# A change to a kernel

A Trainium2 kernel in raw Bass. Each change is traced through the code before it is run; then its result is given, and at the end why.

## The inputs

From the reference program:

~~~python
D_MODEL = 1024
BATCH = 1
SEQ = 256
DEPTH = 1
HEAD_DIM = 128
N_HEADS_MOBA = 8
N_HEADS_GDN = 8
MOBA_WIDTH = N_HEADS_MOBA * HEAD_DIM
GDN_WIDTH = N_HEADS_GDN * HEAD_DIM
MOBA_BLOCK = 256
MOBA_TOPK = 3
MOBA_Q_CHUNK = 32
GDN_CHUNK = 64
CONV_WIDTH = 4
ROPE_THETA = 10000.0
D_FF = -(-8 * D_MODEL // (3 * 256)) * 256
PLE_DIM = 256
EPS = 1e-6
IN_SIZES = (MOBA_WIDTH, MOBA_WIDTH, MOBA_WIDTH, 3 * GDN_WIDTH, GDN_WIDTH,
            N_HEADS_GDN, N_HEADS_GDN, D_MODEL, D_MODEL)
IN_SPLITS = tuple(int(s) for s in np.cumsum(IN_SIZES)[:-1])
IN_WIDTH = int(sum(IN_SIZES))
MEM_LEN = 256
DA_HEADS = 4
DA_QK_DIM = 64
DA_V_DIM = 2 * DA_QK_DIM
DA_WIDTH = DA_HEADS * DA_V_DIM
QK_WIDTH = DA_HEADS * 2 * DA_QK_DIM
POOL_WINDOWS = (2, 4, 8, 16)
POOL_GROUPS = len(POOL_WINDOWS)
POOL_WIDTH = D_MODEL - DA_WIDTH
POOL_GROUP_DIM = POOL_WIDTH // POOL_GROUPS
MIX_WIDTH = DA_WIDTH + POOL_WIDTH
IN_WIDTH_2 = 2 * QK_WIDTH + DA_WIDTH + POOL_WIDTH
ROPE_THETA_2 = 500000.0
def setup_inputs(seed=0):
    out = dict(first_inputs(seed))
    for name, value in second_inputs(seed + 1).items():
        if name != "x":
            out[name + "_2"] = value
    return out
def setup_inputs(seed=0):
    import zlib
    import numpy as np
    out = dict(_drawn_inputs(seed))
    spreads = {}
    factors = {'g_mix_pre_2': 4.329,
     'lambda_q1_2': 8.0,
     'lambda_k1_2': 4.389,
     'lambda_q2_2': 3.741,
     'lambda_k2_2': 2.784,
     'g_subln_2': 8.0,
     'g_mix_post_2': 5.521,
     'g_x_pre_2': 6.352,
     'g_mem_2': 4.304,
     'g_x_post_2': 19.439,
     'g_ffn_pre_2': 12.866,
     'g_ffn_post_2': 31.523}
    for name, (base, spread) in spreads.items():
        noise = np.random.default_rng([zlib.crc32(name.encode()), seed]).standard_normal(out[name].shape)
        drawn = base * np.exp(spread * noise) if base else spread * noise
        out[name] = __import__('jax').numpy.asarray(drawn.astype(out[name].dtype))
    for name, factor in factors.items():
        out[name] = (out[name] * factor).astype(out[name].dtype)
    return out
~~~

## The kernel

This version passes the check below. Parts that the changes do not touch are left out, as marked.

~~~python
from contextlib import ExitStack
import numpy as np
import concourse.bass as bass
from concourse import mybir
F32 = mybir.dt.float32
F32R = mybir.dt.float32r
I32 = mybir.dt.int32
ALU = mybir.AluOpType
ACT = mybir.ActivationFunctionType
AX = mybir.AxisListType
P = 128
SEQ = 256
# ... lines 13 to 16 left out
GH = 4
# ... lines 18 to 24 left out
HALF = P // 2
LAM_INIT = 0.2
WINDOWS = (2, 4, 8, 16)
RAW, SPLIT = 4, 6
# ... lines 29 to 41 left out
    row, col = i[:, None], i[None, :]
# ... lines 43 to 68 left out
    def mark(self, *name):
        self.n += 1
        if name:
            self.names[name] = self.n
        return self.sem, 1
# ... lines 74 to 110 left out
    def columns(m, c0, n=512):
        per = UNIT // n
# ... lines 113 to 139 left out
    for step in SCHEDULE:
        if step in EMBEDDED:
# ... lines 142 to 147 left out
def build(nc, a, out, known):
# ... lines 149 to 154 left out
    for n, (step, j, _) in enumerate(UNITS):
# ... lines 156 to 175 left out
    with ctx:
# ... lines 177 to 179 left out
        at = [base]
# ... lines 181 to 202 left out
        TOKENS = [P, NT, GH, HD]
# ... lines 204 to 207 left out
        C = big("C", 24, [P, 3 * GH, SEQ])
# ... lines 209 to 213 left out
        T = big("T", 60, [P, NT, GH, HALF])
        Td = big("Td", 62, [P, NT, GH, HALF])
        TT = big("TT", 64, TOKENS)
        X = big("X", 68, [P, NT, GH, HALF])
# ... lines 218 to 226 left out
        AT = big("AT", 86, TOKENS)
# ... lines 228 to 231 left out
        S = big("S", 72, [P, GH, HD])
# ... lines 233 to 279 left out
        ident, tri, ones = square(0), square(1), square(2)
# ... lines 281 to 334 left out
        Q = [ctx.enter_context(nc.psum_tensor(f"Q{n}", [P, 512], F32)) for n in range(4)]
        diff_banks = [[Q[0], Q[1], Q[2]], [Q[3], L[0], L[2]]]
        tensor_done, scalar_done, vector_done = sem("tensor_done"), sem("scalar_done"), sem("vector_done")
# ... lines 338 to 340 left out
        PE = Done(tensor_done, known.get("pe"))
        AC = Done(scalar_done, known.get("act"))
# ... lines 343 to 348 left out
        def fed(step, units=None):
# ... lines 350 to 358 left out
        def conv_bank(gr, part, ct):
            if (gr, part) == (0, 0):
                return L[ct][:, 0:SEQ]
            pair = Q[2:4] if (gr, part) == (0, 1) else L[2 * (part % 2):2 * (part % 2) + 2]
            return pair[ct // 2][:, (ct % 2) * SEQ:(ct % 2 + 1) * SEQ]
        @block.sync
        def _(sp):
            for t in range(NT):
                sp.dma_start(x0[:, t, :], a["x"][0][t * P:(t + 1) * P, :]).then_inc(landed[f"x{t}"], 16)
            for n, (step, _, src) in enumerate(UNITS):
                if n >= RAW:
                    sp.wait_ge(w_lo_there, n - RAW + 1)
                dst = raw[:, n % RAW, :].rearrange("p (k n) -> p k n", k=src.shape[1])
                sp.dma_start(dst, src).then_inc(w_landed[n % RAW], 16)
# ... lines 373 to 397 left out
        def _(pe):
            mm, turn = nc.tensor.matmul, nc.tensor.transpose
# ... lines 400 to 431 left out
            def row_piece(step, j, t, c, sH, sL, k_tiles):
# ... lines 433 to 441 left out
                elif j == k_tiles - 1:
                    last.then_inc(*PE.mark(step, "bank", 2 * t + c))
# ... lines 444 to 513 left out
            def skewed_columns(first, second, first_banks, second_banks):
# ... lines 515 to 517 left out
                column_unit(first[0], first[1], first_banks, tiles=(0,))
                turn_half(source, 0, 1)
                column_unit(first[0], first[1] + 1, first_banks, tiles=(0,))
                bank_free(source, 0, 1)
                column_unit(second[0], second[1], second_banks, tiles=(0,))
                wait_low(source, 0, 1)
                for j in range(2, 4):
                    column_unit(first[0], first[1] + j, first_banks, tiles=(0,))
                turn_half(source, 1, 0)
                column_unit(second[0], second[1] + 1, second_banks, tiles=(0,))
                wait_low(source, 1, 0)
                bank_free(source, 1, 0)
                column_unit(first[0], first[1], first_banks, tiles=(1,))
                turn_half(source, 1, 1)
                column_unit(first[0], first[1] + 1, first_banks, tiles=(1,))
                bank_free(source, 1, 1)
                for j in range(2):
                    column_unit(second[0], second[1] + j, second_banks, tiles=(1,), used=0)
                wait_low(source, 1, 1)
                column_unit(first[0], first[1] + 2, first_banks, tiles=(1,))
                column_unit(first[0], first[1] + 3, first_banks, tiles=(1,), used=3)
# ... lines 539 to 564 left out
            def turn_tiles(step, src, tiles, ready):
                for j in tiles:
                    for t in range(NT):
                        pe.wait_ge(*ready(j, t))
                        for i in range(2):
                            last = turn(Q[j][:, i * SEQ + t * P:i * SEQ + (t + 1) * P],
                                        src[:, t, (2 * j + i) * P:(2 * j + i + 1) * P], ident)
                    last.then_inc(*PE.mark(step, "turned", j))
            def turn_half(source, t, half):
# ... lines 574 to 583 left out
                for i in range(4):
                    last = turn(Q[2 * t + half][:, i * P:(i + 1) * P], src[:, t, (4 * half + i) * P:(4 * half + i + 1) * P], ident)
                last.then_inc(*PE.mark(source, "turned", t, half))
            def wait_low(source, t, half):
                pe.wait_ge(*VE(source, "lo", t, half))
            def turn_embedding():
                pe.wait_ge(landed["p"], 16)
                pe.wait_ge(*VE(("mem",), "lo", 3))
                for i in range(2):
                    for t in range(NT):
                        last = turn(Q[3][:, i * SEQ + t * P:i * SEQ + (t + 1) * P], pt[:, t, i * P:(i + 1) * P], ident)
                last.then_inc(*PE.mark(("p",), "turned"))
# ... lines 596 to 606 left out
            def heads2(part):
                for pair in range(2):
                    b = 2 * part + pair
                    for i in range(2):
                        for t in range(NT):
                            hh = 2 * pair + i
                            last = turn(Q[b][:, i * SEQ + t * P:i * SEQ + (t + 1) * P],
                                        qk2[:, t, part, 2 * hh:2 * hh + 2, :].rearrange("p m d -> p (m d)"), ident)
                    last.then_inc(*PE.mark(("heads2",), "turned", b))
            def keys(step, banks, between=None):
                for pair in range(2):
                    if pair and between:
                        between()
                    for k in range(KD):
                        n0 = NUMBER[step, k // 2]
                        if pair == 0 and k % 2 == 0:
                            pe.wait_ge(w_lo_there, n0 + 1)
                        wH, wL = unit(n0, 2)
                        for ct in (pair, pair + 2):
                            bank = banks[ct // 2][:, (ct % 2) * SEQ:(ct % 2 + 1) * SEQ]
                            sH, sL = wH[:, k % 2, ct * P:(ct + 1) * P], wL[:, k % 2, ct * P:(ct + 1) * P]
                            mm(bank, sH, mH[:, k, :], start=k == 0, stop=False)
                            mm(bank, sH, mL[:, k, :], start=False, stop=False)
                            last = mm(bank, sL, mH[:, k, :], start=False, stop=k == KD - 1)
                        if pair == 1 and k % 2 == 1:
                            last.then_inc(w_used, 1)
            def turn_probs(j, bank):
                pe.wait_ge(*VE(("probs",), "probs", min(j, 1), GH - 1))
                for i in range(GH):
                    last = turn(bank[:, i * P:(i + 1) * P], pd[:, i, j * P:(j + 1) * P], ident)
                last.then_inc(*PE.mark(("probs",), "probs turned", j))
# ... lines 638 to 640 left out
            def cross_turn(t):
                for half in range(2):
# ... lines 643 to 645 left out
                    for i in range(4):
                        last = turn(Q[half][:, i * P:(i + 1) * P], cq[:, t, (4 * half + i) * P:(4 * half + i + 1) * P], ident)
                    last.then_inc(*PE.mark(("cross",), "turned", t, half))
            def cross_scores(t):
                step = ("cross",)
                for i in range(GH):
# ... lines 652 to 656 left out
                    bank = L[2 * t + i // 2][:, (i % 2) * SEQ:(i % 2 + 1) * SEQ]
                    for k in range(2):
                        last = mm(bank, cqT[:, 2 * i + k, t * P:(t + 1) * P], xkT[:, 2 * i + k, :], start=k == 0, stop=k == 1)
                    if i % 2:
                        last.then_inc(*PE.mark(step, "scores", t, i // 2))
            def cross_probs(t):
                step = ("cross",)
                for j in range(2):
# ... lines 665 to 667 left out
                    for i in range(GH):
                        last = turn(Q[2 * t + j][:, i * P:(i + 1) * P], cp[:, t, i, j * P:(j + 1) * P], ident)
                    last.then_inc(*PE.mark(step, "probs turned", t, j))
# ... lines 671 to 682 left out
            def conv(gr, part, inside_=None):
# ... lines 684 to 704 left out
                for pair in range(1 if late else 0, 2):
                    for k in range(KD):
                        if pair == 0 and k == 2 and inside_:
                            inside_()
                        if pair == 0 and k % 2 == 0:
                            pe.wait_ge(w_lo_there, n0 + k // 2 + 1)
                        wH, wL = unit(n0 + k // 2, 2)
                        for ct in (pair, pair + 2):
                            bank = conv_bank(gr, part, ct)
                            sH, sL = wH[:, k % 2, ct * P:(ct + 1) * P], wL[:, k % 2, ct * P:(ct + 1) * P]
                            mm(bank, sH, uH[:, k, :], start=k == 0, stop=False)
                            mm(bank, sH, uL[:, k, :], start=False, stop=False)
                            last = mm(bank, sL, uH[:, k, :], start=False, stop=k == KD - 1)
                        if pair == 1 and k % 2 == 1:
# ... lines 719 to 750 left out
            for step in SCHEDULE:
                kind = step[0]
                if kind == "u":
# ... lines 754 to 756 left out
                    pe.wait_ge(landed["ident"], 16)
                    pe.wait_ge(landed["cwr"], 16)
                    pe.wait_ge(landed["ln0"], 16)
                    turn(L[3][:, 0:n], cwr[0:n, :], ident[0:n, 0:n]).then_inc(*PE.mark(step, "taps"))
                    warm(5)
                    for t in range(NT):
                        for j in range(4):
                            pe.wait_ge(*(VE(step, "scaled", 1, j) if t == 1 and j < 2 else AC(step, "scaled", t, j // 2)))
                            for i in range(2):
                                last = turn(Q[j][:, i * SEQ + t * P:i * SEQ + (t + 1) * P], xn0[:, t, (2 * j + i) * P:(2 * j + i + 1) * P], ident)
                            if t == 1:
                                last.then_inc(*PE.mark(step, "turned", j))
                elif step in INSIDE:
                    continue
# ... lines 771 to 777 left out
                elif kind == "rates":
                    pe.wait_ge(*VE(("ba",), "turned"))
                    for t in range(NT):
                        last = turn(Q[1][:, t * 16:t * 16 + 16], baT[0:16, t * P:(t + 1) * P], ident[0:16, 0:16])
# ... lines 782 to 787 left out
                elif kind == "tok":
                    gr = step[1]
                    for part in range(3):
                        for t in range(NT):
# ... lines 792 to 799 left out
                            for i in range(GH):
                                last = turn(Q[b % 3][:, i * P:(i + 1) * P], C[:, part * GH + i, t * P:(t + 1) * P], ident)
                            last.then_inc(*PE.mark(step, "turned", part, t))
# ... lines 803 to 818 left out
                elif kind == "feat":
# ... lines 820 to 825 left out
                    for b, (what, t) in enumerate(lots):
# ... lines 827 to 831 left out
                        for i in range(GH):
                            last = turn(Q[b % 3][:, i * P:(i + 1) * P], src[what](t, i), ident)
                        last.then_inc(*PE.mark(step, "turned", b))
# ... lines 835 to 843 left out
                elif kind == "att":
                    gr = step[1]
                    for b in range(4):
                        part, pair = b // 2, b % 2
                        pe.wait_ge(*VE(("moba", gr, part), "rope", 1))
                        pe.wait_ge(*VE(("feat", gr), "attn", 1, 1))
                        for i in range(2):
                            for t in range(NT):
                                last = turn(Q[b][:, i * SEQ + t * P:i * SEQ + (t + 1) * P], mtok[:, part, t, 2 * pair + i, :], ident)
                        last.then_inc(*PE.mark(step, "turned", b))
# ... lines 854 to 864 left out
                    for b, j in enumerate((0, 1, 2)):
                        if b == 1:
                            fill(step, 3, (0,))
                        pe.wait_ge(*VE(step, "probs", 2 if b else 0))
                        for i in range(GH):
                            last = turn(Q[b][:, i * P:(i + 1) * P], pr[:, i, j * P:(j + 1) * P], ident)
                        last.then_inc(*PE.mark(step, "probs turned", b))
                    fill(step, 3, (1,))
                    pe.wait_ge(*AC(("moba", gr, 2), "v", 1))
                    pe.wait_ge(*AC(step, "probs", 2))
                    for i in range(GH):
                        bank = Q[3 if i < 2 else 0]
                        c0 = (i % 2) * SEQ
                        mm(bank[:, c0:c0 + SEQ], mtok[:, 2, 0, i, :], prT[:, i, 0:SEQ], start=True, stop=False)
                        last = mm(bank[:, c0 + P:c0 + SEQ], mtok[:, 2, 1, i, :], prT[:, i, SEQ:3 * P], start=False, stop=True)
                        if i % 2:
                            last.then_inc(*PE.mark(step, "out", i // 2))
                elif kind in ("proj_b", "w_out", "ple_gate", "xq", "xo"):
                    skewed_rows(step)
                elif kind == "inv":
                    gr = step[1]
                    fill(step, 0)
                    diagonal = [slice(0, HALF), slice(HALF, P)]
# ... lines 888 to 896 stand in the diff
                    for t in range(NT):
                        turn_blocks(Q[t], Td, t).then_inc(*PE.mark(step, "T0", t))
                    fill(step, 1)
                    for l in range(1, LEVELS):
                        A = [Q[2], Q[3], Q[0], Q[1]] if l % 2 else Q
                        top = l == LEVELS - 1
                        for t in range(NT):
                            pe.wait_ge(*(VE(step, "T", l - 1, t) if l > 1 else AC(step, "T", 0, t)))
                            for i in range(GH):
                                for b, d in enumerate(diagonal):
                                    if top and b == 0:
                                        continue
                                    k = diagonal[0] if top else d
                                    last = mm(tiles(A[t], i)[b], AT[k, t, i, d], T[k, t, i, :], start=True, stop=True)
                            last.then_inc(*PE.mark(step, "X", l, t))
                        if l > 1:
                            for t in range(NT):
                                turn_blocks(A[2 + t], T, t).then_inc(*PE.mark(step, "turned", l, t))
                        fill(step, l + 1, (0,) if l == LEVELS - 1 else None)
                        for t in range(NT):
                            pe.wait_ge(*VE(step, "X", l, t))
                            if l > 1:
                                pe.wait_ge(*AC(step, "TT", l, t))
                            for i in range(GH):
                                if top:
                                    d = diagonal[1]
                                    last = mm(tiles(A[t], i)[0], X[d, t, i, :], TT[d, t, i, d], start=True, stop=True)
                                else:
                                    for b, d in enumerate(diagonal):
                                        last = mm(tiles(A[t], i)[b], Td[d, t, i, :], X[d, t, i, :], start=True, stop=True)
                            last.then_inc(*PE.mark(step, "Y", l, t))
                elif kind == "scan":
                    gr = step[1]
                    iv = ("inv", gr)
                    fill(iv, LEVELS, (1,))
                    pe.wait_ge(*VE(iv, "TT", LEVELS - 1, 1))
                    for t in range(NT):
                        for i in range(GH):
                            last = mm(Q[t][:, i * P:(i + 1) * P], TT[:, t, i, :], tok[:, t, 2, i, :], start=True, stop=True)
                        last.then_inc(*PE.mark(step, "u", t))
                    for i in range(GH):
                        last = mm(Q[2][:, i * P:(i + 1) * P], kbe[:, i, :], TT[:, 1, i, :], start=True, stop=True)
                    last.then_inc(*PE.mark(step, "wT"))
                    pe.wait_ge(*AC(step, "u", 0))
                    for i in range(GH):
                        last = mm(Q[3][:, i * P:(i + 1) * P], kdec[:, i, :], vn[:, 0, i, :], start=True, stop=True)
                    last.then_inc(*PE.mark(step, "S"))
                    for i in range(GH):
                        last = mm(Q[0][:, i * P:(i + 1) * P], aT[:, 0, i, :], vn[:, 0, i, :], start=True, stop=True)
                    last.then_inc(*PE.mark(step, "o", 0))
                    pe.wait_ge(*AC(step, "S"))
                    for i in range(GH):
                        last = mm(Q[2][:, i * P:(i + 1) * P], wT[:, i, :], S[:, i, :], start=True, stop=True)
# ... lines 950 to 972 left out
                elif kind == "ffn":
# ... lines 974 to 978 left out
                    if c == 0:
                        skewed_columns((step, 0), (step, half), [L[0], L[2]], [L[1], L[3]])
                        continue
                    for j in range(half):
                        column_unit(step, j, [Q[0], Q[1]] if c == 1 else [L[0], L[2]], n)
                    if c > 0:
                        prev = ("ffn", blk, c - 1)
                        pe.wait_ge(*VE(prev, "hidden", 1))
                        for j in range(2):
                            for i in range(2):
                                for t in range(NT):
                                    last = turn(Q[2 * (c % 2) + j][:, i * SEQ + t * P:i * SEQ + (t + 1) * P],
                                                hm[:, t, (2 * j + i) * P:(2 * j + i + 1) * P], ident)
                            last.then_inc(*PE.mark(prev, "turned", j))
                    for j in range(half, 2 * half):
                        column_unit(step, j, [L[1], L[3]] if c < 5 else [Q[1], Q[0]], n)
                elif kind == "down":
# ... lines 996 to 999 left out
                    for k in range(KF - TAIL):
                        if k == 1:
                            pe.wait_ge(*VE(prev, "hidden", 1))
                            for i in range(2):
                                for t in range(NT):
                                    last = turn(Q[0][:, i * SEQ + t * P:i * SEQ + (t + 1) * P], hm[:, t, i * P:(i + 1) * P], ident)
                            last.then_inc(*PE.mark(prev, "turned", 0))
# ... lines 1007 to 1022 left out
                elif kind == "in2":
# ... lines 1024 to 1026 left out
                    elif c == 3:
# ... lines 1028 to 1032 left out
                        turn(Q[3][:, 0:4], psr[:, :], ident[0:4, 0:4]).then_inc(*PE.mark(("pool",), "scale"))
# ... lines 1034 to 1051 left out
                elif kind == "diff":
                    pe.wait_ge(*AC(("heads2",), "heads", 3))
                    banks = diff_banks
                    for i in range(GH):
                        for m in range(2):
                            d = slice(64 * m, 64 * m + 64)
# ... lines 1058 to 1061 left out
                    for i in range(GH):
                        for m in range(2):
                            d = slice(64 * m, 64 * m + 64)
# ... lines 1065 to 1086 left out
                elif kind == "dnorm":
                    for j in range(4):
                        column_unit(("xkv", 2), j, [Q[0], Q[3]], sH=mH, sL=mL)
                    for t in range(NT):
                        pe.wait_ge(*VE(step, "da", t * GH + GH - 1))
                        for i in range(GH):
                            last = turn(Q[1 + t][:, i * P:(i + 1) * P], da[:, t, i, :], ident)
                        last.then_inc(*PE.mark(step, "turned", t))
# ... lines 1095 to 1113 left out
        def _(act):
            made = [0]
            copy, actf = nc.scalar.copy, nc.scalar.activation
            def split_up_to(n):
                while made[0] < min(n, len(UNITS)):
# ... lines 1119 to 1130 left out
                    copy(halves[SLOT[u]][0], raw[:, u % RAW, :]).then_inc(w_hi_there, 1)
                    made[0] += 1
            def hi_wide(step, dst, tiles=range(4)):
                for j in tiles:
                    act.wait_ge(*PE(step, "turned", j))
                    copy(dst[:, 2 * j:2 * j + 2, :], Q[j][:].rearrange("p (k n) -> p k n", k=2)).then_inc(*AC.mark(step, "hi", j))
            def hi_half(step, t, half):
                act.wait_ge(*PE(step, "turned", t, half))
                copy(uH[:, 4 * half:4 * half + 4, t * P:(t + 1) * P], Q[2 * t + half][:].rearrange("p (k n) -> p k n", k=4)).then_inc(*AC.mark(step, "hi", t, half))
# ... lines 1140 to 1143 left out
            def keys_out(c, banks):
                step = ("xkv", c)
                act.wait_ge(*fed(step))
                for b in range(2):
                    copy(xkT[:, 4 * c + 2 * b:4 * c + 2 * b + 2, :], banks[b][:].rearrange("p (k n) -> p k n", k=2)).then_inc(*AC.mark(step, b))
            def values_out(c, banks):
                step = ("xkv", c)
                act.wait_ge(*fed(step))
                for t in range(NT):
                    copy(xv[:, t, (c - 2) * 512:(c - 1) * 512], banks[t][:]).then_inc(*AC.mark(step, t))
            def heads2(part):
                dst = dkT if part else dqT
                for pair in range(2):
                    b = 2 * part + pair
                    act.wait_ge(*PE(("heads2",), "turned", b))
                    actf(dst[:, 2 * pair:2 * pair + 2, :], Q[b][:].rearrange("p (h d) -> p h d", h=2), ACT.Copy,
                         scale=1.0 if part else 0.125).then_inc(*AC.mark(("heads2",), "heads", b))
            def cross_heads(t):
                act.wait_ge(*PE(("cross",), "turned", t, 1))
# ... lines 1163 to 1169 left out
            def cross_probs(t):
                for j in range(2):
                    act.wait_ge(*PE(("cross",), "probs turned", t, j))
                    copy(cpT[:, j, :, t * P:(t + 1) * P], Q[2 * t + j][:].rearrange("p (h d) -> p h d", h=GH)).then_inc(*AC.mark(("cross",), "probs", t, j))
            def cross_hi(t):
                for c in range(2):
                    act.wait_ge(*PE(("cross",), "out", t, c))
                    copy(uH[:, 4 * c:4 * c + 4, t * P:(t + 1) * P], Q[2 * t + c][:].rearrange("p (h d) -> p h d", h=4)).then_inc(*AC.mark(("cross",), "hi", t, c))
            def kept(what, t, c):
                act.wait_ge(*VE(("norm", what), "next", t, c))
                copy(h[:, t, c * 512:(c + 1) * 512], L[2 * t + c][:]).then_inc(*AC.mark(("norm", what), "kept", t, c))
# ... lines 1181 to 1183 left out
            def row_sum(what, b):
                t, c = b // 2, b % 2
                src_step = SOURCE[what]
                act.wait_ge(*(PE(src_step, "bank", b) if b < 3 else fed(src_step)))
                cc = slice(c * 512, (c + 1) * 512)
# ... lines 1189 to 1196 left out
            def load(name, dst, src, *waits, **how):
                for wt in waits:
                    act.wait_ge(*wt)
                act.dma_start(dst, src, **how).then_inc(landed[name], 16)
            def parameters(what):
                done = VE(("norm", what), "next", 1, 1)
                if what == "mix":
# ... lines 1204 to 1207 left out
                    for n, v_ in enumerate(("lambda_q1_2", "lambda_k1_2", "lambda_q2_2", "lambda_k2_2")):
# ... lines 1209 to 1225 left out
            load("ident", table[:, 0:P], a["table"][:, 0:P])
# ... lines 1227 to 1229 left out
            for step in SCHEDULE:
# ... lines 1231 to 1235 left out
                if kind == "u":
# ... lines 1237 to 1243 left out
                    for half in range(2):
                        cc = slice(half * 512, (half + 1) * 512)
# ... lines 1246 to 1249 left out
                    for j in (1, 3):
                        act.wait_ge(*PE(step, "turned", j))
# ... lines 1252 to 1282 left out
                elif kind == "tok":
                    def token_major(part, t):
                        act.wait_ge(*PE(step, "turned", part, t))
                        if part == 0 and t == 0 and step[1] == 1:
                            act.wait_ge(*PE(("scan", 0), "o", 1))
                        copy(tok[:, t, part, :, :], Q[(part * NT + t) % 3][:].rearrange("p (h d) -> p h d", h=GH)).then_inc(*AC.mark(step, "out", part, t))
# ... lines 1289 to 1310 left out
                elif kind == "moba":
                    _, gr, part = step
                    if part == 2:
# ... lines 1314 to 1316 left out
                        for t in range(NT):
                            copy(mtok[:, 2, t, :, :], L[2 + t][:].rearrange("p (h d) -> p h d", h=GH)).then_inc(*AC.mark(step, "v", t))
                elif kind == "feat":
# ... lines 1320 to 1322 left out
                    for b in range(7):
                        if b == 3:
                            fill(step, 1)
                        act.wait_ge(*PE(step, "turned", b))
                        copy(outs[b], Q[b % 3][:].rearrange("p (h d) -> p h d", h=GH)).then_inc(*AC.mark(step, "out", b))
                    fill(step, 2)
                    fill(step, 3)
                elif kind == "att":
                    gr = step[1]
                    outs = [qTa[:, 0:2, :], qTa[:, 2:4, :], kTa[:, 0:2, :], kTa[:, 2:4, :]]
                    for b in range(4):
                        act.wait_ge(*PE(step, "turned", b))
# ... lines 1335 to 1342 left out
                                p_, q_ = pr[:, i, P:3 * P], Q[1 + i // 2][:, (i % 2) * SEQ:(i % 2 + 1) * SEQ]
                            n_ = t * GH + i
                            act.wait_ge(*VE(step, "max", 1 + i // 2 if t else 0))
                            actf(p_, q_, ACT.Exp, bias=nm[:, n_:n_ + 1], accum_out=rs[:, n_:n_ + 1]).then_inc(*AC.mark(step, "exp", t, i))
                    for i in range(1, 4):
                        fill(step, i)
                    for b in range(3):
                        act.wait_ge(*PE(step, "probs turned", b))
                        copy(prT[:, :, b * P:(b + 1) * P], Q[b][:].rearrange("p (h d) -> p h d", h=GH)).then_inc(*AC.mark(step, "probs", b))
                    for b in range(2):
                        act.wait_ge(*PE(step, "out", b))
                        copy(yH[:, gr * GH + 2 * b:gr * GH + 2 * b + 2, :], Q[3 if b == 0 else 0][:].rearrange("p (h d) -> p h d", h=2)).then_inc(*AC.mark(step, "hi", b))
                elif kind in ("z", "ga", "gb"):
                    c = step[1]
                    act.wait_ge(*fed(step))
                    dst = {"z": z, "ga": gs, "gb": gsb}[kind]
                    fn = ACT.Silu if kind == "z" else ACT.Sigmoid
                    banks = {"z": ((0, 1), (2, 3)), "ga": ((0, 1), (0, 1)), "gb": ((2, 3), (0, 1))}[kind][c]
                    for t in range(NT):
                        last = actf(dst[:, t, c * 512:(c + 1) * 512], L[banks[t]][:], fn)
# ... lines 1363 to 1373 stand in the diff
                            for t in range(NT):
# ... lines 1375 to 1385 stand in the diff
                        act.wait_ge(*PE(step, "u", t))
                        copy(vn[:, t], Q[t][:].rearrange("p (h d) -> p h d", h=GH)).then_inc(*AC.mark(step, "u", t))
                    act.wait_ge(*PE(step, "wT"))
                    copy(wT[:], Q[2][:].rearrange("p (h d) -> p h d", h=GH)).then_inc(*AC.mark(step, "wT"))
                    act.wait_ge(*PE(step, "S"))
                    copy(S[:], Q[3][:].rearrange("p (h d) -> p h d", h=GH)).then_inc(*AC.mark(step, "S"))
                    gr = step[1]
                    for t in range(NT):
                        act.wait_ge(*PE(step, "o", t))
                        ot = Q[t][:].rearrange("p (h d) -> p h d", h=GH)
                        actf(sq[t][:], ot, ACT.Square).then_inc(*AC.mark(step, "sq", t))
                    if gr == 1:
                        load("mem", mem[:], tokens(a["mem_2"][0]), PE(("scan", 1), "o", 1), VE(("scan", 1), "sum", 1))
                        load("lnm", lnm[:], a["g_mem_2"].rearrange("(k p) -> p k", p=P), VE(("inv", 1), "TT", LEVELS - 1, 1),
                             allow_slow_non_contiguous=True)
                elif kind == "yb":
                    for i in range(KD):
                        if i >= 4:
                            hi_half(step, (i - 4) // 2, i % 2)
                        fill(step, i)
# ... lines 1406 to 1422 left out
                elif kind == "down":
                    prev = ("ffn", step[1], 5)
                    if step[1] == 1:
# ... lines 1426 to 1428 left out
                        for j in range(4):
                            act.wait_ge(*PE(("mem",), "turned", j))
# ... lines 1431 to 1435 left out
                        act.wait_ge(*PE(("p",), "turned"))
                        copy(pH[:], Q[3][:].rearrange("p (k n) -> p k n", k=2)).then_inc(*AC.mark(("p",), "hi"))
# ... lines 1438 to 1449 left out
                elif kind == "norm":
# ... lines 1451 to 1456 left out
                    if what == "ffn2":
# ... lines 1458 to 1460 left out
                        copy(hg[:, 0, 0:512], L[3][:]).then_inc(*AC.mark(("norm", what), "last"))
                        continue
# ... lines 1463 to 1491 left out
                elif kind == "ffn":
# ... lines 1493 to 1508 left out
                    for c_ in todo:
# ... lines 1510 to 1520 left out
                        for j in range(2 if c_ < 5 else 1):
                            act.wait_ge(*PE(prev, "turned", j))
                            bank = Q[2 * ((c_ + 1) % 2) + j]
                            copy(hH[:, 4 * c_ + 2 * j:4 * c_ + 2 * j + 2, :], bank[:].rearrange("p (k n) -> p k n", k=2)).then_inc(*AC.mark(prev, "hi", j))
                    split_up_to(FREED[consumed - 1] - 1)
                elif kind == "in2":
                    c = step[1]
                    def projected(t):
                        src = L[(0, 1, 1, 0)[c] + 2 * t][:]
                        if c < 2:
                            dst, src = qk2[:, t, c, :, :], src.rearrange("p (h d) -> p h d", h=2 * GH)
                        elif c == 2:
                            dst, src = v2[:, t, :, :], src.rearrange("p (h d) -> p h d", h=GH)
                        else:
                            dst = u2[:, t, :]
                        actf(dst, src, ACT.Copy, scale=rstd_h[:, t:t + 1]).then_inc(*AC.mark(step, t))
                    if c == 0:
                        split_past(step, 1)
                        for t in range(NT):
                            act.wait_ge(*VE(("next", "ple"), "rstd", t))
                            cc = slice(t * ROPE2, (t + 1) * ROPE2)
# ... lines 1542 to 1550 left out
                    else:
                        if c == 2:
                            split_past(step, 1)
                            heads2(1)
                            for b in range(2):
                                act.wait_ge(*PE(("pool",), "pooled", b))
                                copy(poolT[:, 2 * b:2 * b + 2, :], L[2 * b][:].rearrange("p (k n) -> p k n", k=2)).then_inc(*AC.mark(("pool",), "pooled", b))
# ... lines 1558 to 1583 left out
                elif kind == "xkv":
                    c = step[1]
                    if c == 1:
                        for b in range(3):
                            act.wait_ge(*PE(("probs",), "probs turned", b))
                            copy(pdT[:, :, b * P:(b + 1) * P], Q[3 if b == 1 else 0][:].rearrange("p (h d) -> p h d", h=GH)).then_inc(*AC.mark(("probs",), "probs", b))
# ... lines 1590 to 1604 left out
                elif kind == "dnorm":
                    split_past(("xkv", 2), 3)
                    for t in range(NT):
                        act.wait_ge(*PE(step, "turned", t))
                        copy(uH[:, 0:4, t * P:(t + 1) * P], Q[1 + t][:].rearrange("p (k n) -> p k n", k=4)).then_inc(*AC.mark(step, "hi", t))
                    values_out(2, [Q[0], Q[3]])
                    split_freed(("out2",), KD - TAIL - 1)
                elif kind == "xq":
                    split_freed(step, KD - TAIL - 1)
                    def queries(t, c):
                        act.wait_ge(*(PE(step, "bank", 2 * t + c) if 2 * t + c < 3 else fed(step)))
# ... lines 1616 to 1643 left out
        def _(dve):
# ... lines 1645 to 1662 left out
            def rsqrt(dst, src, *name, bank=None):
                n = src.shape[1]
                t_ = rt[:, 0:n]
                y = dst if bank is None else bank[:, 0:n]
                ts(y.bitcast(I32), src.bitcast(I32), -0.5, 1597463007.0, ALU.mult, ALU.add)
                for i in range(3):
                    stt(t_, src, -0.5, y, ALU.mult, ALU.mult)
                    tt(t_, t_, y, ALU.mult)
                    stt(dst if i == 2 else y, t_, 1.5, y, ALU.add, ALU.mult, *(name if i == 2 else ()))
            def rsqrt_one(dst, src, *name):
                y, t_, u_ = dst, rt[:, 0:1], rt[:, 1:2]
# ... lines 1674 to 1684 left out
            def lo_wide(step, dH, dL, tiles=range(4)):
                for j in tiles:
# ... lines 1687 to 1689 left out
            def heads(bank, n=GH):
                return bank[:].rearrange("p (h d) -> p h d", h=n)
# ... lines 1692 to 1714 left out
            def added(what, t, half):
                post, pre = RES[what]
                step = ("norm", what)
                b, cc = 2 * t + half, slice(half * 512, (half + 1) * 512)
# ... lines 1719 to 1727 left out
            def scaled(what, t, half):
                if RES[what][1]:
                    b, cc = 2 * t + half, slice(half * 512, (half + 1) * 512)
# ... lines 1731 to 1736 left out
            def roped(step, t):
                _, gr, part = step
                if t == 0:
                    dve.wait_ge(*fed(step))
                    if gr == 1 and part == 0:
                        dve.wait_ge(*PE(("att", 0), "turned", 3))
# ... lines 1743 to 1754 left out
            for step in SCHEDULE:
                kind = step[0]
                if kind == "u":
# ... lines 1758 to 1766 left out
                    for j in range(2):
                        cc = slice(j * SEQ, (j + 1) * SEQ)
                        vector_next(V.tensor_scalar(xn0[:, 1, cc], x0[:, 1, cc], rstd0[:, 1:2], None, ALU.mult), step, "scaled", 1, j)
                    for j in range(4):
                        if j % 2:
                            dve.wait_ge(*AC(step, "hi", 2 * j + 1))
                        else:
                            dve.wait_ge(*PE(step, "turned", j))
# ... lines 1775 to 1785 left out
                elif kind == "ba":
                    dve.wait_ge(*PE(step))
                    v(V.tensor_copy(baT[0:16, :], Q[0][0:16, 0:SEQ]), step, "turned")
                elif kind == "rates":
                    dve.wait_ge(*PE(step))
                    v(V.tensor_copy(ba, Q[1][:, 0:32]), step, "ba")
                    a_, b_ = Q[1][:, 32:48], Q[2][:, 0:16]
                    av = a_.rearrange("p (t n) -> p t n", t=NT)
# ... lines 1794 to 1804 left out
                elif kind == "conv":
# ... lines 1806 to 1809 left out
                    for ct in range(4):
# ... lines 1811 to 1813 left out
                        dst = C[:, part * GH + ct, :]
# ... lines 1815 to 1871 left out
                elif kind == "within":
# ... lines 1873 to 1875 left out
                    for t in range(NT):
                        dve.wait_ge(*AC(("decay", gr), "decay", t))
                        for pair in range(2):
                            dve.wait_ge(*PE(("feat", gr), "kk", t, pair))
# ... lines 1880 to 1888 left out
                elif kind == "att":
# ... lines 1890 to 1893 left out
                    for pair in range(2):
                        dve.wait_ge(*PE(step, "scores", 1 + pair))
# ... lines 1896 to 1913 left out
                elif kind == "inv":
                    gr = step[1]
                    def blocks(bank):
                        return bank[:, 0:GH * HALF].rearrange("p (h d) -> p h d", h=GH)
# ... lines 1918 to 1920 left out
                    for l in range(1, LEVELS):
                        A = [Q[2], Q[3]] if l % 2 else [Q[0], Q[1]]
                        for t in range(NT):
                            dve.wait_ge(*PE(step, "X", l, t))
# ... lines 1925 to 1927 left out
                                v(V.tensor_copy(X[upper, t], blocks(A[t])[upper]), step, "X", l, t)
# ... lines 1929 to 1951 left out
                elif kind == "proj_a":
                    dve.wait_ge(*AC(("ga", 1)))
                    for t in range(NT):
                        for c in range(2):
                            b = 2 * t + c
                            dve.wait_ge(*(PE(step, "bank", b) if b < 3 else fed(step)))
                            gt = gs[:, t, c * 512:(c + 1) * 512]
                            vector_next(V.tensor_tensor(gt, gt, L[2 * t + c][:], ALU.mult), step, "mul", 2 * t + c)
                elif kind == "proj_b":
                    dve.wait_ge(*AC(("gb", 1)))
                    def merged(t, c):
                        b = 2 * t + c
                        dve.wait_ge(*(PE(("proj_b",), "bank", b) if b < 3 else fed(("proj_b",))))
# ... lines 1965 to 2113 left out
                elif kind == "diff":
                    for m in range(2):
# ... lines 2116 to 2119 left out
                        for pair in range(2):
                            dve.wait_ge(*PE(step, "scores", m, 1 + pair))
# ... lines 2122 to 2151 left out
                elif kind == "cross":
                    def copy_heads(t):
                        dve.wait_ge(*PE(step, "turned", t, 0))
                        ts(cqT[:, 0:4, t * P:(t + 1) * P], heads(Q[0]), 1.0 / 16, None, ALU.mult, None, step, "heads", t)
                    def largest(t):
                        for pair in range(2):
                            dve.wait_ge(*PE(step, "scores", t, pair))
# ... lines 2159 to 2198 left out
~~~

## The check

Each version is built for the chip and then run in the instruction-level simulator with its race detector on. The run must end, and the outputs must be finite and agree with the reference within bounds. A version can fail by a data race, a semaphore race, a deadlock, NaN or inf, wrong values, a read of memory that it has not written, or a refusal by the build. The simulator fills memory that was never written with NaN and refuses most reads of bytes that still belong to an earlier tile. The race detector takes semaphore waits and drains, with what follows from them, as order. Queue order serves between TensorE's matmuls and transposes, except in the row-tile case below; on another engine it does not order a compute instruction's write after an earlier compute instruction's read, whatever the distance. It also counts as data races, when nothing orders them, two engines on one PSUM bank and 32-partition quadrant, reads included; two matmuls from different row tiles of one tiling mode into one bank and quadrant; and two Pool instructions in which different Q7 cores both read or both write the same 16 partitions, the cores being counted from each operand's start partition. A wait on an engine's compute instruction covers its earlier compute instructions. Most reads of SBUF or PSUM bytes last written under another tensor's name are refused, padding included.

## Change 1, to the kernel above

~~~diff
--- before.py
+++ after.py
@@ -888,9 +888,8 @@
                     def tiles(bank, i):
                         return [bank[d, i * HALF:(i + 1) * HALF] for d in diagonal]
                     def turn_blocks(bank, src, t):
-                        for i in range(GH):
-                            for b, d in enumerate(diagonal):
-                                last = mm(tiles(bank, i)[b], src[d, t, i, :], ident[d, d], start=True, stop=True)
+                        for pair in range(2):
+                            last = turn(bank[:, pair * P:(pair + 1) * P], src[:, t, 2 * pair:2 * pair + 2, :].rearrange("p h d -> p (h d)"), ident)
                         return last
                     pe.wait_ge(*VE(step, "Td"))
                     pe.wait_ge(*VE(("att", gr), "lo", 1))
@@ -1363,11 +1362,16 @@
                     last.then_inc(*AC.mark(step))
                 elif kind == "inv":
                     fill(step, 0)
-                    def blocks(bank):
-                        return bank[:, 0:GH * HALF].rearrange("p (h d) -> p h d", h=GH)
+                    diagonal = (slice(0, HALF), slice(HALF, P))
+                    def copy_blocks(dst, bank):
+                        for odd, a_ in enumerate(diagonal):
+                            turned = bank[a_, 0:GH * HALF].rearrange("p (h b d) -> p h b d", h=2, b=2)
+                            for b, d in enumerate(diagonal):
+                                last = copy(dst(d)[:, odd::2], turned[:, :, b, :])
+                        return last
                     for t in range(NT):
                         act.wait_ge(*PE(step, "T0", t))
-                        copy(T[:, t], blocks(Q[t])).then_inc(*AC.mark(step, "T", 0, t))
+                        copy_blocks(lambda d: T[d, t], Q[t]).then_inc(*AC.mark(step, "T", 0, t))
                     for l in range(1, LEVELS):
                         fill(step, l)
                         if l > 1:
@@ -1375,11 +1379,9 @@
                                 act.wait_ge(*PE(step, "turned", l, t))
                                 bank = Q[t] if l % 2 else Q[2 + t]
                                 if l < LEVELS - 1:
-                                    copy(Td[:, t], blocks(bank)).then_inc(*AC.mark(step, "TT", l, t))
+                                    copy_blocks(lambda d: Td[d, t], bank).then_inc(*AC.mark(step, "TT", l, t))
                                 else:
-                                    for d in (slice(0, HALF), slice(HALF, P)):
-                                        last = copy(TT[d, t, :, d], blocks(bank)[d])
-                                    last.then_inc(*AC.mark(step, "TT", l, t))
+                                    copy_blocks(lambda d: TT[d, t, :, d], bank).then_inc(*AC.mark(step, "TT", l, t))
                     fill(step, LEVELS)
                 elif kind == "scan":
                     for t in range(NT):
~~~

### Trace

**1. The hunks.**
- Hunk 1, PE `turn_blocks`: eight `mm` of 64×64 blocks against `ident[d, d]` become two `turn` of [128, 128] into `bank[:, pair * P:(pair + 1) * P]`. The source is `src[:, t, 2 * pair:2 * pair + 2, :]` of `Td` or `T`, the banks are `Q[t]` and `A[2 + t]`, and the marks are "T0" and "turned".
- Hunk 2, ACT: `blocks` is replaced by `copy_blocks`, four copies, first used from `Q[t]` into `T[d, t]` with mark ("T", 0, t).
- Hunk 3, ACT: `copy_blocks` writes `Td[d, t]` for middle levels and `TT[d, t, :, d]` for the top level, with mark ("TT", l, t).

**2. Old layout.** `mm(tiles(bank, i)[b], src[d, t, i, :], ident[d, d])` computes lhsT.T @ rhs. So bank[d_b row c, i·64 + r] = src[d_b row r, t, i, c]. After the copy, dst[d_b row c, t, i, r] = src[d_b row r, t, i, c]: each block is transposed and stays in its partition half b. This is the target.

**3. New layout in PSUM.** `T` and `Td` are [P, NT, GH, HALF], so heads 2·pair and 2·pair+1 lie next to each other. `(h d)` merges into 128 contiguous columns, f = odd·64 + c. The transpose gives bank[f, pair·128 + p] = in[p, f] with p = b·64 + r, that is bank[odd·64 + c, pair·128 + b·64 + r] = src[b·64 + r, t, 2·pair + odd, c]. Pair 0 fills columns 0–127 and pair 1 fills 128–255 on all 128 partitions, the same footprint as the old 4·64 = 256 columns.

**4. Does `copy_blocks` restore the target?** `turned = bank[a_, 0:256]` is split as h=2, b=2, d=64, so the column is h·128 + b·64 + r with h = pair. `dst(d)[:, odd::2]` selects heads odd and odd+2, which is 2h + odd.
- odd 0, b 0: partitions 0–63, columns 0–63 and 128–191, go to partitions 0–63, heads 0 and 2.
- odd 0, b 1: partitions 0–63, columns 64–127 and 192–255, go to partitions 64–127, heads 0 and 2.
- odd 1, b 0: partitions 64–127, columns 0–63 and 128–191, go to partitions 0–63, heads 1 and 3.
- odd 1, b 1: partitions 64–127, columns 64–127 and 192–255, go to partitions 64–127, heads 1 and 3.

Each gives dst[b·64 + c, t, 2h + odd, r] = src[b·64 + r, t, 2h + odd, c], equal to step 2. For the top level `TT[d, t, :, d]` is [64, 4, 64], and `odd::2` leaves [64, 2, 64] against [64, 2, 64]. The values agree, and the written bytes are the same set as before.

**5. Are the operands legal?** The middle two copies move data across partition halves, 0→64 and 64→0. Both sides take partitions from dim 0 alone, as the Trainium skill, "SBUF — State Buffer", requires, and start at 0 or 64. Whether ScalarE may write at another start partition than it reads, the Trainium skill does not say. The dtype given by `big` stands in left-out lines, and a transpose writes its input dtype uncast into the F32 bank. The printed `turn` calls from `C` and `mtok` use the same `ident`. No printed line shows a refusal, so this point stays open.

**6. Does the transpose read unwritten bytes?** The old loop read `src[d, t, i, :]` for both halves and all four heads. The two transposes read that same set, so no new bytes are read. ACT reads 256 columns on 128 partitions, all written by the two transposes before the mark.

**7. ACT neighbours.** The four copies write disjoint (half, head parity) regions and read one bank from one engine. The mark sits on the last copy, and a wait on it covers the earlier three. The number of `AC.mark` and `PE.mark` calls is unchanged, so semaphore values stay as they were and no wait moves or disappears. The write of `Td` still follows `act.wait_ge(*PE(step, "turned", l, t))`, which covers earlier PE reads of `Td`.

**8. PE writes per bank, with row tile R, for t = 0.** Is every pair of writes from different row tiles into one bank and quadrant ordered? In the old code non-top writes put R0 on partitions 0–63 and R64 on 64–127, so they never met. The top level is different: X uses `k = diagonal[0]` into `tiles[1]` (R0 into partitions 64–127), and Y uses `d = diagonal[1]` into `tiles[0]` (R64 into partitions 0–63). LEVELS is left out, so parity is kept general.
- A[0] at level l is the bank that was A[2] at level l−1, which received `turn_blocks`, and A[0] at level l−2, which received X and Y. At l = 1, A[0] = Q[2]; at l = 2, A[0] = Q[0], which held T0.
- Top X in A[t] (R0, upper half) follows the Y of level top−2 (R64, upper half).
- Top Y (R64, lower half) follows the Y of level top−2 (R0, lower half).

**9. What orders those pairs?** Top X waits `VE(step, "T", l - 1, t)`. Top Y waits `VE(step, "X", l, t)`, which follows `dve.wait_ge(*PE(step, "X", l, t))` and so covers every earlier PE instruction. For top X, the VE mark of level top−1 comes after DVE's printed wait on PE "X" of level top−1, which is later than the Y of level top−2. Both pairs are ordered by semaphores, and neither depended on the removed matmuls.

**10. The new transposes against tiled matmuls.** `turn_blocks(A[2 + t], T, t)` at level l writes the bank of the Y of level l−1. It follows the wait on VE "T" (l−1, t), which also orders the read of `T`. The full 128×128 transpose is another tiling mode than the 64×64 matmuls, so the rule on row tiles of one mode does not apply and queue order holds. The next write, X at level l+1, follows in queue order. ACT's read of that bank precedes it: Y of level l waits `AC(step, "TT", l, t)`, and at l = 2 the wait `AC(step, "T", 0, t)` of level 1 covers T0. The change removes tiled writes and adds none.

**11. Accumulation bits.** Every matmul of "inv" has `start=True, stop=True`. Per the Trainium skill, "PSUM — Partial Sum Buffer", such a start clears bits, not data, so columns 0–127 survive the second transpose. What `fill` places in banks is left out; the banks touched by `turn_blocks` are unchanged.

**12. Weighing.** The layout matches on all four copies, the counts and waits are unchanged, and no race follows from the printed lines. The riskiest new access is the cross-half copy from `turned[:, :, b, :]` into `dst(d)[:, odd::2]`. Its order is closed by `act.wait_ge(*PE(step, "turned", l, t))` and its values by step 4. The remaining risk is a refusal of the partition shift or of the transpose dtype (step 5). The forecast is a pass.

Verdict before the run: it passes the check (chance of passing: 77 in 100).

### Result

The version passed the check. It also gave the right result on a Trainium2 chip.

## Why change 1 passed

A near version failed with a data race:

~~~text
PsumBankConflict: PSUM bank conflict (core 0): PE WRITE(Q0) and the earlier PE WRITE(Q0) both use PSUM bank 4, partitions 0-31, and nothing orders them: the earlier instruction is PE instruction #736 and engine PE is only synchronized with PE instructions through #727. PSUM collision: two Tensor Engine matmuls from different row tiles (stationary operands at SBUF partitions 0 and 64, tiling mode 64x64) write the same PSUM bank quadrant (partitions 0-63 and 0-63) without ordering. The PE array runs different row tiles of one tiling mode concurrently; on trn2 this is NRT error 1004 (PSUM_COLLISION) at 4 or more fp32 columns per matmul and silently wrong sums at 1-2 columns.
[cut]
~~~

From that version to this one (the hunks that bear on the fault; 2 others are left out):

~~~diff
--- before.py
+++ after.py
@@ -889,12 +889,7 @@
                         return [bank[d, i * HALF:(i + 1) * HALF] for d in diagonal]
                     def turn_blocks(bank, src, t):
-                        for i in range(GH):
-                            for b, d in enumerate(diagonal):
-                                last = mm(tiles(bank, i)[b], src[d, t, i, :], ident[d, d], start=True, stop=True)
+                        for pair in range(2):
+                            last = turn(bank[:, pair * P:(pair + 1) * P], src[:, t, 2 * pair:2 * pair + 2, :].rearrange("p h d -> p (h d)"), ident)
                         return last
-                    def placed(l):
-                        for i0 in range(0, GH, 2):
-                            for i, b in ((i0, 0), (i0 + 1, 1), (i0, 1), (i0 + 1, 0)):
-                                yield (i, b, b, i) if l == 1 else (i, b, i % 2, i0 + b)
                     pe.wait_ge(*VE(step, "Td"))
                     pe.wait_ge(*VE(("att", gr), "lo", 1))
@@ -907,22 +902,14 @@
                         for t in range(NT):
                             pe.wait_ge(*(VE(step, "T", l - 1, t) if l > 1 else AC(step, "T", 0, t)))
-                            if top:
-                                for i in range(GH):
-                                    k, d = diagonal
-                                    last = mm(tiles(A[t], i)[1], AT[k, t, i, d], T[k, t, i, :], start=True, stop=True)
-                            else:
-                                for i, b, group, place_ in placed(l):
-                                    d = diagonal[b]
-                                    last = mm(tiles(A[t], place_)[group], AT[d, t, i, d], T[d, t, i, :], start=True, stop=True)
+                            for i in range(GH):
+                                for b, d in enumerate(diagonal):
+                                    if top and b == 0:
+                                        continue
+                                    k = diagonal[0] if top else d
+                                    last = mm(tiles(A[t], i)[b], AT[k, t, i, d], T[k, t, i, :], start=True, stop=True)
                             last.then_inc(*PE.mark(step, "X", l, t))
                         if l > 1:
                             for t in range(NT):
-                                if top:
-                                    last = turn_blocks(A[2 + t], T, t)
-                                else:
-                                    for pair in range(2):
-                                        last = turn(A[2 + t][:, pair * P:(pair + 1) * P],
-                                                    T[:, t, 2 * pair:2 * pair + 2, :].rearrange("p h d -> p (h d)"), ident)
-                                last.then_inc(*PE.mark(step, "turned", l, t))
+                                turn_blocks(A[2 + t], T, t).then_inc(*PE.mark(step, "turned", l, t))
                         fill(step, l + 1, (0,) if l == LEVELS - 1 else None)
                         for t in range(NT):
@@ -1377,9 +1363,14 @@
                 elif kind == "inv":
                     fill(step, 0)
-                    def blocks(bank):
-                        return bank[:, 0:GH * HALF].rearrange("p (h d) -> p h d", h=GH)
+                    diagonal = (slice(0, HALF), slice(HALF, P))
+                    def copy_blocks(dst, bank):
+                        for odd, a_ in enumerate(diagonal):
+                            turned = bank[a_, 0:GH * HALF].rearrange("p (h b d) -> p h b d", h=2, b=2)
+                            for b, d in enumerate(diagonal):
+                                last = copy(dst(d)[:, odd::2], turned[:, :, b, :])
+                        return last
                     for t in range(NT):
                         act.wait_ge(*PE(step, "T0", t))
-                        copy(T[:, t], blocks(Q[t])).then_inc(*AC.mark(step, "T", 0, t))
+                        copy_blocks(lambda d: T[d, t], Q[t]).then_inc(*AC.mark(step, "T", 0, t))
                     for l in range(1, LEVELS):
                         fill(step, l)
~~~

The easiest break is two row tiles writing one PSUM bank quadrant with no order between them. The Trainium skill, "PSUM — Partial Sum Buffer", states that this collides, and the message agrees.

The near version left the transposed blocks shuffled and compensated on TensorE with `placed(l)`. For l > 1 it yields `(i, b, i % 2, i0 + b)`. The X matmul reads `AT[d, t, i, d]` with `d = diagonal[b]` but writes `tiles(A[t], place_)[group]`. For i0 = 0, entry (0, 0, 0, 0) writes partitions 0–63 from row tile 0, and entry (0, 1, 0, 1) writes partitions 0–63 from row tile 64, with no wait between. At l = 2, A[0] is Q[0], which fits "partitions 0 and 64, tiling mode 64x64" on Q0. These are likely #736 and the later write; the message names no lines.

This version keeps `mm(tiles(A[t], i)[b], AT[k, t, i, d], ...)` with `k = d` below the top level, so each row tile owns its half. The shuffle is undone on ScalarE by `copy(dst(d)[:, odd::2], turned[:, :, b, :])`, behind the PE "turned" or "T0" wait. The top level crosses halves from one row tile per loop, behind VE waits. The chip run gave the right result.

The trace in hindsight. Step 4 decided the values, and steps 8 to 10 decided the race: they tracked the row tile of each write per partition half, which is the property the near version lost. The result settles both doubts of step 5: the build accepted the cross-half ScalarE copies and the transposes, and the chip gave right values. Step 9 rested on the left-out line that marks VE "T" coming after the printed wait on PE "X". Step 10 took from the same left-out lines that this mark covers the write of `T` and DVE's read of the Y bank. Step 11 left the banks of `fill` unseen.

To carry over. When a change reshuffles 64×64 blocks in PSUM, list for every tiled matmul the start partition of its operands against the output partitions and bank. Two different row tiles of one tiling mode writing one bank quadrant need a semaphore wait or an explicit drain between them, whereas a re-layout done in the evacuating copy adds no TensorE write.
